# A change to a kernel

A Trainium2 kernel in Tile for eight cores. Each change is traced through the code before it is run; then its result is given, and at the end why.

## The inputs

From the reference program:

~~~python
D_MODEL = 1024
BATCH = 1
SEQ = 256
DEPTH = 2
N_MEM = 256
POOL_WINDOWS = (2, 4, 8, 16)
N_POOL_GROUPS = 4
POOL_WIDTH = D_MODEL // 2
POOL_GROUP = POOL_WIDTH // N_POOL_GROUPS
CONV_WIDTH = D_MODEL // 2
CONV_K = 3
N_XHEADS = 4
XHEAD_DIM = D_MODEL // N_XHEADS
D_FF = 2816
N_EXPERTS = 8
TOP_K = 2
D_FF_EXPERT = 3584
EPS = 1e-6
N_DENSE = (DEPTH + 1) // 2
N_MOE = DEPTH // 2
IN_WIDTH = POOL_WIDTH + 3 * CONV_WIDTH + 2 * D_MODEL
kernel_name = "hybrid_pool_shortconv_xattn_moe"
_drawn_inputs = setup_float32
def setup_float32(seed: int = 0) -> dict:
    key = jax.random.key(0)
    ks = jax.random.split(key, 32)
    f32 = jnp.float32
    def nrm(k, shape, fan_in):
        return jax.random.normal(k, shape, f32) * (fan_in ** -0.5)
    def gain(k, shape):
        return 1.0 + 0.05 * jax.random.normal(k, shape, f32)
    return {
        "x": jax.random.normal(ks[0], (BATCH, SEQ, D_MODEL), f32),
        "mem": jax.random.normal(ks[1], (BATCH, N_MEM, D_MODEL), f32),
        "g_mix": gain(ks[2], (DEPTH, D_MODEL)),
        "w_in": nrm(ks[3], (DEPTH, D_MODEL, IN_WIDTH), D_MODEL),
        "w_pool_group": nrm(ks[4], (DEPTH, N_POOL_GROUPS, POOL_GROUP, POOL_GROUP), POOL_GROUP),
        "pool_scale": gain(ks[5], (DEPTH, POOL_WIDTH)),
        "w_pool_out": nrm(ks[6], (DEPTH, POOL_WIDTH, D_MODEL), POOL_WIDTH),
        "conv_w": nrm(ks[7], (DEPTH, CONV_K, CONV_WIDTH), CONV_K),
        "w_conv_out": nrm(ks[8], (DEPTH, CONV_WIDTH, D_MODEL), CONV_WIDTH),
        "w_mix_out": nrm(ks[9], (DEPTH, D_MODEL, D_MODEL), D_MODEL),
        "g_xattn": gain(ks[10], (DEPTH, D_MODEL)),
        "g_mem": gain(ks[11], (DEPTH, D_MODEL)),
        "w_xq": nrm(ks[12], (DEPTH, D_MODEL, D_MODEL), D_MODEL),
        "w_xk": nrm(ks[13], (DEPTH, D_MODEL, D_MODEL), D_MODEL),
        "w_xv": nrm(ks[14], (DEPTH, D_MODEL, D_MODEL), D_MODEL),
        "w_xo": nrm(ks[15], (DEPTH, D_MODEL, D_MODEL), D_MODEL),
        "g_ffn": gain(ks[16], (DEPTH, D_MODEL)),
        "w_ff_gate": nrm(ks[17], (N_DENSE, D_MODEL, D_FF), D_MODEL),
        "w_ff_up": nrm(ks[18], (N_DENSE, D_MODEL, D_FF), D_MODEL),
        "w_ff_down": nrm(ks[19], (N_DENSE, D_FF, D_MODEL), D_FF),
        "w_router": nrm(ks[20], (N_MOE, D_MODEL, N_EXPERTS), D_MODEL),
        "w_e_gate": nrm(ks[21], (N_MOE, N_EXPERTS, D_MODEL, D_FF_EXPERT), D_MODEL),
        "w_e_up": nrm(ks[22], (N_MOE, N_EXPERTS, D_MODEL, D_FF_EXPERT), D_MODEL),
        "w_e_down": nrm(ks[23], (N_MOE, N_EXPERTS, D_FF_EXPERT, D_MODEL), D_FF_EXPERT),
        "g_final": gain(ks[24], (D_MODEL,)),
    }
def setup_float32(seed=0):
    import zlib
    import numpy as np
    out = dict(_drawn_inputs(seed))
    spreads = {}
    factors = {'g_xattn': 3.273, 'g_mem': 2.887}
    for name, (base, spread) in spreads.items():
        noise = np.random.default_rng([zlib.crc32(name.encode()), seed]).standard_normal(out[name].shape)
        drawn = base * np.exp(spread * noise) if base else spread * noise
        out[name] = __import__('jax').numpy.asarray(drawn.astype(out[name].dtype))
    for name, factor in factors.items():
        out[name] = (out[name] * factor).astype(out[name].dtype)
    return out
def setup_inputs():
    return {k: jnp.asarray(v).astype(jnp.bfloat16) for k, v in setup_float32(0).items()}
~~~

## The kernel

This version passes the check below. Parts that the changes do not touch are left out, as marked.

~~~python
import numpy as np
import ml_dtypes
import concourse.bass as bass
from concourse import mybir
BF = mybir.dt.bfloat16
F16 = mybir.dt.float16
F32 = mybir.dt.float32
I32 = mybir.dt.int32
ACT = mybir.ActivationFunctionType
ALU = mybir.AluOpType
AX = mybir.AxisListType
E8 = ("core_a", "core_b", "hbm")
EPS = 1e-6
CAPS = (88, 56, 56, 56)
ALL8 = [list(range(8))]
SBUF_BYTES = 212960
def input_shard_spec():
    return {
        "x": (None, None, E8),
        "g_mix": (None, E8),
        "g_xattn": (None, E8),
        "w_pool_out": (None, None, E8),
# ... lines 23 to 31 left out
        "w_ff_down": (None, E8, None),
        "w_router": (None, E8, None),
        "w_e_gate": (None, E8, None, None),
        "w_e_up": (None, E8, None, None),
        "w_e_down": (None, E8, None, None),
    }
def const_tables():
    bf = ml_dtypes.bfloat16
    ident = np.eye(128, dtype=np.float32)
    tri = (np.arange(128)[:, None] < np.arange(128)[None, :]).astype(np.float32)
    i = np.arange(128)
    gq = (i[:, None] % 32 == i[None, :] % 32).astype(np.float32)
    iota = np.broadcast_to(np.arange(256, dtype=np.float32), (128, 256))
    shared = np.concatenate([ident, tri, gq, iota], axis=1).astype(bf)
    band = np.zeros((8, 128, 2, 256), np.float32)
    t = np.arange(256)
    for r in range(8):
        w = 2 ** (r // 2 + 1)
        m = ((t[:, None] <= t[None, :]) & (t[:, None] > t[None, :] - w)) / np.minimum(t[None, :] + 1, w)
        m = m - np.eye(256)
        band[r] = m.reshape(2, 128, 256).transpose(1, 0, 2)
    own = np.full((8, 128, 2), -1.0, np.float32)
    onehot = np.zeros((8, 128, 8), np.float32)
    for r in range(8):
        for j in range(32):
            own[r, 32 * (r % 4) + j, r // 4] = 128 + j
        onehot[r, :, r] = 1.0
    row16 = np.broadcast_to((112.0 + i % 16)[None, :, None], (8, 128, 1))
    per = np.concatenate([band.reshape(8, 128, 512), own, onehot, row16], axis=2).astype(bf)
    return shared, per
class Packer:
    def __init__(self, pool):
        self.pool = pool
        self.used = []
        self.n = 0
        self.cache = {}
    def place(self, nbytes, p0, p1):
        nbytes = (nbytes + 31) // 32 * 32
        busy = sorted((o, o + s) for o, s, a, b in self.used if a <= p1 and b >= p0)
        off = 0
        for lo, hi in busy:
# ... lines 73 to 78 left out
    def tile(self, shape, dt, p0, p1, name, off=None):
# ... lines 80 to 86 left out
        return self.pool.tile(shape, dt, name=f"{name}_{self.n}", offset=off)
def kernel(tc, ins, outs):
    with tc.manual_schedule():
        kernel_body(tc, ins, outs)
def kernel_body(tc, ins, outs):
    nc = tc.nc
    V, S, G, PE = nc.vector, nc.scalar, nc.gpsimd, nc.tensor
    shared_np, per_np = const_tables()
    shared_d = nc.inline_tensor(shared_np, name="shared_tab")
    per_d = nc.inline_tensor(per_np, name="percore_tab")
    pid_s = nc.sync.partition_id()
    pid_pe = nc.tensor.partition_id()
    pid_v = nc.vector.partition_id()
    with tc.sbuf_pool(name="sb", bufs=1) as sb, tc.psum_pool(name="ps", bufs=7) as psp:
        pk = Packer(sb)
        T = pk.tile
        def bank(name, dt=F32):
            return psp.tile([128, 512 if dt == F32 else 1024], dt, name=name, tag="bank")
        def warm(n):
            wp = bank("warm_ps")
            for _ in range(n):
                PE.matmul(wp[:], wsrc[0][:, 0:128], wsrc[0][:, 0:512], start=True, stop=True)
        wrm = T([128, 512], BF, 0, 0, "wrm")
        G.memset(wrm[:], 0.0)
        wsrc = [wrm]
        def mm(out, lhsT, rhs, start, stop):
            return PE.matmul(out, lhsT, rhs, start=start, stop=stop)
        plan = [((2, "x"), 3), ((3, "x"), 3), ((4, "x"), 4), ((4, "c"), 3), ((4, "m"), 2), ((5, "x"), 3), ((5, "s"), 2), ((6, "k"), 23)]
        chunk_phase = [key[0] for key, n in plan for _ in range(n)]
        assert len(chunk_phase) == 43
        chunk_off = [pk.place(2048 if c in (38, 42) else 4096, ph, 9) for c, ph in enumerate(chunk_phase)]
        for nm, sz, p0 in (("eactm", 28 * 88 * 2, 7), ("eacto", 28 * 56 * 2, 7), ("opart", 4096, 6), ("hgm", 8 * 88 * 2, 6), ("hgo", 8 * 56 * 2, 6)):
            p1 = {"eactm": 9, "eacto": 9, "opart": 10, "hgm": 7, "hgo": 7}[nm]
# ... lines 120 to 125 left out
        gate = [None]
        def after(inst):
            gate[0] = inst
        def load(out, in_):
            i = nc.sync.dma_start(out=out, in_=in_)
            if gate[0] is not None:
                tc.add_manual_dep(i.ins, gate[0].ins.name, mybir.DependencyInfo(mybir.DependencyClass.Sync, mybir.DependencyReason.DATA), reason="pace")
                gate[0] = None
            return i
        def load_chunk():
            c = next_chunk[0]
            next_chunk[0] += 1
            if c < 28:
                i, w, src, nm = (c // 2, wgc, eg, "wg") if c % 2 == 0 else (c // 2, wuc, eu, "wu")
                w[i] = T([128, 8, 256], BF, 0, 0, f"{nm}{i}", off=chunk_off[c])
                load(w[i][:], src[:, :, 256 * i : 256 * i + 256])
            else:
                i = c - 28
                if i < 7:
                    nf, f0, nn, n0 = 4, 4 * i, 512, 0
                else:
                    j, f0, nn = (i - 7) % 4, 8 * ((i - 7) % 4), 256
                    nf, n0 = 8 if j < 3 else 4, 512 + 256 * ((i - 7) // 4)
                wdc[i] = T([128, nf, nn], BF, 0, 0, f"wd{i}", off=chunk_off[c])
                load(wdc[i][:], ed[:, f0 : f0 + nf, n0 : n0 + nn])
        def moe_loads(key):
            for k, n in plan:
                if k == key:
                    for _ in range(n):
                        load_chunk()
        xo = T([128, 2, 128], BF, 0, 0, "xo")
        nc.scalar.dma_start(out=xo[:], in_=ins["x"][0].rearrange("(p j) c -> p j c", j=2))
        tab = T([128, 640], BF, 0, 10, "tab")
        nc.scalar.dma_start(out=tab[:], in_=shared_d[:, :])
        ident, tri, gq, iota = tab[:, 0:128], tab[:, 128:256], tab[:, 256:384], tab[:, 384:640]
        gall_bf = T([128, 6], BF, 0, 6, "gall_bf")
        with nc.allow_non_contiguous_dma(reason="small vectors"):
            nc.scalar.dma_start(out=gall_bf[:, 0:2], in_=ins["g_mix"][:, :].rearrange("l p -> p l"))
        per = T([128, 523], BF, 0, 10, "per")
        band = per[:, 0:512].rearrange("p (a t) -> p a t", a=2)
        own_bf, onehot, row16 = per[:, 512:514], per[:, 514:522], per[:, 522:523]
        gme_bf = T([128, 2, 8], BF, 0, 4, "gme_bf")
        gf1_bf = T([128, 8], BF, 0, 10, "gf1_bf")
        psc_bf = T([128, 2, 4], BF, 0, 4, "psc_bf")
        cw_bf = T([128, 6], BF, 0, 4, "cw_bf")
        wr_bf = T([128, 8], BF, 0, 10, "wr_bf")
        gfin = T([128, 256], BF, 0, 10, "gfin")
        def win_load(l, w):
            src = ins["w_in"][l]
            a = src[:, 0:2048].rearrange("(p k) (s c) -> p k s c", k=8, s=4)
            b = src[:, 2048:4096].rearrange("(p k) (s c) -> p k s c", k=8, s=2)
            for s in (1, 3, 0, 2):
                load(w[:, :, 64 * s : 64 * s + 64], a[:, :, s, bass.ds(pid_s * 64, 64)])
            yield
            for s in range(2):
                load(w[:, :, 256 + 128 * s : 384 + 128 * s], b[:, :, s, bass.ds(pid_s * 128, 128)])
                yield
        win0 = T([128, 8, 512], BF, 0, 1, "win0")
        with nc.allow_non_contiguous_dma(reason="small vectors"):
            wl0 = win_load(0, win0)
            next(wl0)
            nc.scalar.dma_start(out=psc_bf[:], in_=ins["pool_scale"][:, :].rearrange("l (g p) -> p l g", p=128))
            nc.scalar.dma_start(out=cw_bf[64:128, :].rearrange("p (l k) -> p l k", l=2), in_=ins["conv_w"][:, :, :].rearrange("l k c -> c l k"))
        def small_vecs():
            with nc.allow_non_contiguous_dma(reason="small vectors"):
                load(gall_bf[:, 2:4], ins["g_xattn"][:, :].rearrange("l p -> p l"))
                load(gme_bf[:], ins["g_mem"][:, :].rearrange("l (p k) -> p l k", k=8))
                load(gall_bf[:, 4:6], ins["g_ffn"][:, bass.ds(pid_s * 128, 128)].rearrange("l p -> p l"))
        def late_vecs():
            with nc.allow_non_contiguous_dma(reason="small vectors"):
                load(gf1_bf[:], ins["g_ffn"][1].rearrange("(k p) -> p k", p=128))
                load(wr_bf[:], ins["w_router"][0])
                gf2 = ins["g_final"].rearrange("(o q f) -> o q f", o=1, q=4)
                for q in range(4):
                    load(gfin[32 * q : 32 * q + 32, :], gf2[0, q : q + 1].to_broadcast([32, 256]))
        ident16t = T([128, 128], F16, 0, 6, "ident16")
        V.tensor_copy(out=ident16t[:], in_=ident)
        ident16 = ident16t[:]
        ones = T([128, 128], BF, 0, 10, "ones")
        V.memset(ones[:], 1.0)
        mhalf2 = T([128, 2], F32, 0, 10, "mhalf2")
        G.memset(mhalf2[:], -0.5)
        onesf = T([128, 1], F32, 0, 10, "onesf")
        V.memset(onesf[:], 1.0)
        wpo, wcv, wmx, wgp = [], [], [], []
        def pool_load(l):
            d = T([128, 4, 128], BF, 0, 4, f"wgp{l}")
            load(d[:], ins["w_pool_group"][l].rearrange("g c d -> c g d"))
            a = T([128, 4, 128], BF, 0, 4, f"wpo{l}")
            load(a[:], ins["w_pool_out"][l].rearrange("(g p) c -> p g c", p=128))
            wpo.append(a), wgp.append(d)
        def conv_load(l):
            b = T([128, 4, 128], BF, 0, 4, f"wcv{l}")
            load(b[:], ins["w_conv_out"][l].rearrange("(p k) c -> p k c", k=4))
            wcv.append(b)
        def mix_load(l):
            c = T([128, 8, 128], BF, 0, 4, f"wmx{l}")
            load(c[:], ins["w_mix_out"][l].rearrange("(p k) c -> p k c", k=8))
            wmx.append(c)
# ... lines 225 to 229 left out
        def load_k(l):
            load(wk[l][:], ins["w_xk"][l].rearrange("(p k) c -> p k c", k=8))
        def load_q(l):
            load(wq[l][:], ins["w_xq"][l].rearrange("(p k) c -> p k c", k=8))
        def load_mem():
            load(mt0[:], ins["mem"][0].rearrange("(t p) d -> p t d", p=128))
        def load_vo():
            load(wv[:], ins["w_xv"][0].rearrange("(p k) c -> p k c", k=8))
            load(wo[:], ins["w_xo"][0].rearrange("(a p) n -> p a n", p=128))
        NS = 34
# ... lines 240 to 243 left out
        xT = [T([128, 8, 256], F16, 0, 5 + 5 * i, f"xT{i}") for i in range(2)]
# ... lines 245 to 249 left out
        bufs = [vwr, ag_p, ag_c, ag_m, xT[0], xT[1], sst[0], sst[1], ag_s, rcv, xl]
        with tc.collective(replica_groups=ALL8, shared_outs=[b[:] for b in bufs], sems=NS) as cc:
            sem_i = [0]
            def xchg(out, in_, acquire, **kw):
                s = cc.sems[sem_i[0]]
                sem_i[0] += 1
                inc = cc.remote_dma_broadcast_einops(out, in_, remote_sem=s, **kw)
                cc.wait_inc(s, inc, acquire=[acquire])
            def rstd_pow(out, ss):
                V.tensor_scalar(out, ss, 1.0 / 1024, EPS, op0=ALU.mult, op1=ALU.add)
                n = out.shape[-1]
                G.tensor_tensor(out=out, in0=out, in1=mhalf2[:, 0:n], op=ALU.pow)
            ghalf = T([128, 6], F32, 0, 6, "ghalf")
            gall = T([128, 6], F32, 0, 6, "gall")
            V.tensor_copy(out=gall[:, 0:2], in_=gall_bf[:, 0:2])
            xc = T([128, 256], F32, 0, 10, "xc")
            warm(7)
            pt = bank("xo_ps", BF)
            for j in range(2):
                PE.transpose(pt[:, 128 * j : 128 * j + 128], xo[:, j, :], ident)
            V.tensor_copy(out=xc[:].rearrange("c (p j) -> c j p", j=2), in_=pt[:, 0:256].rearrange("c (j p) -> c j p", j=2))
            xcg = T([128, 256], F32, 0, 5, "xcg")
            def pre_x(gcol):
                V.tensor_scalar(xcg[:], xc[:], gall[:, gcol : gcol + 1], None, op0=ALU.mult)
            def send_x(i, gcol, upd=None, half=False, mid=None):
                xb = T([128, 256], F16, 0, 5, "xb")
                sq = T([128, 256], BF, 0, 5, "sqx")
                sp = T([128, 2], F32, 0, 5, "sp")
                if upd is None:
                    V.tensor_scalar(xb[:], xc[:], gall[:, gcol : gcol + 1], None, op0=ALU.mult)
                else:
                    g = ghalf if half else gall
                    V.scalar_tensor_tensor(out=xb[:], in0=upd, scalar=g[:, gcol : gcol + 1], in1=xcg[:], op0=ALU.mult, op1=ALU.add)
                xchg(xT[i][:], xb[:], xT[i][:], repeat="R (a k) f -> S (R a) k f", sizes={"a": 16, "k": 8})
                if upd is not None:
                    V.scalar_tensor_tensor(out=xc[:], in0=upd, scalar=0.5 if half else 1.0, in1=xc[:], op0=ALU.mult, op1=ALU.add)
                if upd is None:
                    V.tensor_tensor(out=sq[:], in0=xc[:], in1=xc[:], op=ALU.mult)
                    warm(4)
                else:
                    S.activation(out=sq[:], in_=xc[:], func=ACT.Square)
                    mid() if mid else warm(3)
                ps = bank("ss_ps")
                for t in range(2):
                    mm(ps[:, t : t + 1], sq[:, 128 * t : 128 * t + 128], ones[:, 0:1], True, True)
                last = V.tensor_copy(out=sp[:], in_=ps[:, 0:2])
                xchg(sst[i][:], sp[:], sst[i][:], repeat="R p t -> S p R t")
                return last
            def norm_cols(i):
                rc = T([128, 2], F32, 0, 5, f"rc{i}")
                V.tensor_reduce(out=rc[:], in_=sst[i][:].rearrange("p r t -> p t r"), axis=AX.X, op=ALU.add)
                rstd_pow(rc[:], rc[:])
                return rc
            onesff = T([128, 128], F32, 0, 4, "onesff")
            V.memset(onesff[:], 1.0)
            def norm_diag(rc):
                dg = T([128, 2, 128], F32, 0, 4, "dg")
                for t in range(2):
                    V.tensor_scalar(dg[:, t, :], ident, rc[:, t : t + 1], None, op0=ALU.mult)
                return dg
            def norm_rows(dg, sq):
                prb = bank("rb_ps")
                for t in range(2):
                    mm(prb[:, 128 * t : 128 * t + 128], onesff[:], dg[:, t, :], True, True)
                rb = T([128, 256], F32, 0, 4, "rb")
                rb2 = T([128, 256], F32, 0, 4, "rb2")
                if sq:
                    S.activation(out=rb2[64:128, :], in_=prb[64:128, 0:256], func=ACT.Square)
                S.copy(out=rb[:], in_=prb[:, 0:256])
                return rb, rb2
            after(send_x(0, 0))
            load(per[:], per_d[bass.ds(pid_s, 1)].rearrange("o p f -> (o p) f"))
            next(wl0), next(wl0)
            pool_load(0)
            conv_load(0)
            small_vecs()
            Fp, dgc = [], []
            wgTs = [None, None]
            def prep_mix_a(l):
                wgT = T([128, 4, 128], F16, 0, 3, "wgT")
                pt = bank("wgT_ps", BF)
                for g in range(4):
                    PE.transpose(pt[:, 128 * g : 128 * g + 128], wgp[l][:, g, :], ident)
                V.tensor_tensor(out=wgT[:], in0=pt[:, 0:512].rearrange("p (g c) -> p g c", g=4), in1=psc_bf[:, l, :].unsqueeze(2).to_broadcast([128, 4, 128]), op=ALU.mult)
                wgTs[l] = wgT
            def prep_mix_b(l):
                pf = bank("F_ps")
                for g in range(4):
                    for k in range(4):
                        lhs = wgTs[l][:, g, :].rearrange("p (i k) -> p k i", k=4)[:, k, :]
                        mm(pf[32 * g : 32 * g + 32, 128 * k : 128 * k + 128], lhs, wpo[l][:, g, :], True, True)
                f = T([128, 4, 128], F16, 0, 4, f"F{l}")
                S.copy(out=f[:].rearrange("p k c -> p (k c)"), in_=pf[:])
                Fp.append(f)
            def prep_dgc(l):
                d = T([128, 3, 64], F16, 0, 4, f"dgc{l}")
                V.tensor_tensor(out=d[64:128], in0=ident[64:128, 64:128].unsqueeze(1).to_broadcast([64, 3, 64]), in1=cw_bf[64:128, 3 * l : 3 * l + 3].unsqueeze(2).to_broadcast([64, 3, 64]), op=ALU.mult)
                dgc.append(d)
            prep_dgc(0), prep_dgc(1)
            memT = T([128, 2, 8, 256], F16, 0, 4, "memT")
            Mt = [T([128, 8, 256], F16, 0, 5, f"M{l}") for l in range(2)]
            mss = T([128, 2], F32, 0, 1, "mss")
            mr = T([128, 2], F32, 0, 1, "mr")
            mj = T([128, 1024], BF, 0, 1, "mj")
            rbm = T([128, 256], F32, 0, 4, "rbm")
            memps = []
            gme = T([128, 2, 8], F32, 0, 4, "gme")
            def prep_mem_stats():
                for t in range(2):
                    S.activation(out=mj[:], in_=mt0[:, t, :], func=ACT.Square, accum_out=mss[:, t : t + 1])
            def prep_mem():
                for kh in range(2):
                    pt = bank("mT_ps", BF)
                    pv = pt[:].rearrange("p (k c) -> p k c", k=4)
                    memps.append(pv)
                    for k in range(4):
                        for t in range(2):
                            PE.transpose(pv[:, k, 128 * t : 128 * t + 128], mt0[:, t, :].rearrange("p (d k) -> p k d", k=8)[:, 4 * kh + k, :], ident)
                warm(4)
                V.tensor_tensor(out=memT[:, 0, 0:4, :], in0=memps[0], in1=gme_bf[:, 0, 0:4].unsqueeze(2).to_broadcast([128, 4, 256]), op=ALU.mult)
                for k in range(4):
                    S.activation(out=memT[:, 0, 4 + k, :], in_=memps[1][:, k, :], func=ACT.Copy, scale=gme[:, 0, 4 + k : 5 + k])
            def prep_mem_diag():
                rstd_pow(mr[:], mss[:])
                dg = T([128, 2, 128], F32, 0, 4, "dgm")
                for t in range(2):
                    V.tensor_scalar(dg[:, t, :], ident, mr[:, t : t + 1], None, op0=ALU.mult)
                return dg
            def prep_mem_rows(dg):
                prb = bank("rbm_ps")
                for t in range(2):
                    mm(prb[:, 128 * t : 128 * t + 128], onesff[:], dg[:, t, :], True, True)
                S.copy(out=rbm[:], in_=prb[:, 0:256])
            def prep_mem1():
                V.tensor_tensor(out=memT[:, 1, 0:4, :], in0=memps[0], in1=gme_bf[:, 1, 0:4].unsqueeze(2).to_broadcast([128, 4, 256]), op=ALU.mult)
                for k in range(4):
                    S.activation(out=memT[:, 1, 4 + k, :], in_=memps[1][:, k, :], func=ACT.Copy, scale=gme[:, 1, 4 + k : 5 + k])
# ... lines 387 to 397 left out
            def prep_k_mm(l):
                pt = bank("kT_ps")
                for c in range(2):
                    for k in range(8):
                        mm(pt[:, 256 * c : 256 * c + 256], wk[l][:, k, 128 * c : 128 * c + 128], memT[:, l, k, :], k == 0, k == 7)
                return pt
            def prep_k_ev(pt):
                V.tensor_tensor(out=kT[:], in0=pt[:].rearrange("p (c m) -> p c m", c=2), in1=rbm[:].unsqueeze(1).to_broadcast([128, 2, 256]), op=ALU.mult)
            def prep_M(l):
# ... lines 407 to 416 left out
            def prep_V():
                pt = bank("vT_ps")
                for c in range(2):
                    for k in range(8):
                        mm(pt[:, 256 * c : 256 * c + 256], wv[:, k, 128 * c : 128 * c + 128], memT[:, bass.ds(pid_pe % 2, 1), k, :].rearrange("p o m -> p (o m)"), k == 0, k == 7)
                vT = T([128, 2, 256], F16, 0, 2, "vT")
                V.tensor_tensor(out=vT[:], in0=pt[:].rearrange("p (c m) -> p c m", c=2), in1=rbm[:].unsqueeze(1).to_broadcast([128, 2, 256]), op=ALU.mult)
                return vT
# ... lines 425 to 437 left out
            def seq(*fs):
                def run(i):
                    after(i)
                    for f in fs:
                        f()
                return run
            hooks = {
                (1, "p"): lambda i: None,
                (1, "c"): seq(lambda: mix_load(0), load_mem, lambda: load_k(0)),
                (1, "m"): seq(lambda: load_q(0), lambda: load(wv[:], ins["w_xv"][0].rearrange("(p k) c -> p k c", k=8))),
                (2, "s"): lambda i: None,
                (3, "f"): seq(lambda: next(wl1), lambda: next(wl1), lambda: moe_loads((3, "f"))),
                (4, "p"): lambda i: None,
                (4, "c"): seq(lambda: moe_loads((4, "c"))),
                (4, "m"): seq(lambda: moe_loads((4, "m"))),
                (5, "s"): seq(lambda: moe_loads((5, "s"))),
            }
            def mixer(l, xt, ri, ph, win, nxt, fill_g=None, fill_c=None, fill_m=None, fill_x=None):
                rc = norm_cols(ri)
                dg = norm_diag(rc)
                hi = slice(64, 128)
                pc = bank("c_ps")
                pv = bank("v_ps")
                for dst, o, col in ((pc, 0, 64), (pv, 0, 192)):
                    for k in range(8):
                        mm(dst[hi, o : o + 256], win[:, k, col : col + 64], xt[:, k, :], k == 0, k == 7)
                c1 = T([128, 256], F32, ph, ph, "c1")
                S.copy(out=c1[hi, :], in_=pc[hi, 0:256])
                rb, rb2 = norm_rows(dg, True)
                pu = bank("u_ps")
                for t in range(2):
                    for k in range(8):
                        mm(pu[:, 64 * t : 64 * t + 64], xt[:, k, 128 * t : 128 * t + 128], win[:, k, 0:64], k == 0, k == 7)
                u = T([128, 2, 64], F16, ph, ph, "u")
                for t in range(2):
                    S.activation(out=u[:, t, :], in_=pu[:, 64 * t : 64 * t + 64], func=ACT.Copy, scale=rc[:, t : t + 1])
                V.tensor_tensor(out=c1[hi, :], in0=c1[hi, :], in1=pv[hi, 0:256], op=ALU.mult)
                zz = T([128, 258], F16, ph, ph, "zz")
                G.memset(zz[64:128, 0:2], 0.0)
                V.tensor_tensor(out=zz[hi, 2:258], in0=c1[hi, :], in1=rb2[hi, :], op=ALU.mult)
                for k in range(8):
                    mm(pc[hi, 256:512], win[:, k, 128:192], xt[:, k, :], k == 0, k == 7)
                pp = bank("p_ps")
                mm(pp[0:64, 0:256], u[:, 0, :], band[:, 0, :], True, False)
                mm(pp[0:64, 128:256], u[:, 1, :], band[:, 1, 128:256], False, True)
                pb = T([128, 256], F16, ph, ph, "pb")
                i_p = S.copy(out=pb[0:64, :], in_=pp[0:64, 0:256])
                xchg(ag_p[:], pb[0:64, :], ag_p[:], repeat="R (a k) f -> S (R a) k f", sizes={"a": 16, "k": 4})
                hooks[ph, "p"](i_p)
                b1 = T([128, 256], F32, ph, ph, "b1")
                V.tensor_tensor(out=b1[hi, :], in0=pc[hi, 256:512], in1=rb[hi, :], op=ALU.mult)
                po = bank("co_ps")
# ... lines 490 to 530 left out
                return send_x(*nxt, upd=px[:, 0:256], half=True, mid=fill_x)
            def attention(l, xt, ri, ph, fill_e=None, fill_s=None, rc=None):
                rc = rc or norm_cols(ri)
                st = T([128, 8], F32, ph, ph, "st")
# ... lines 535 to 564 left out
                return po[:, 0:256]
            def ffn(xt, ri, ph):
                dg = norm_diag(norm_cols(ri))
                act = T([128, 3, 256], BF, ph, ph, "act")
# ... lines 569 to 584 left out
                def fd(s2, i):
                    w = 128 if i < 2 else 96
                    for j in range(2):
                        s = 2 * s2 + j
                        mm(pds[s2][:, 256 * j : 256 * j + 256], wfd[0:w, i, 128 * s : 128 * s + 128], act[0:w, i, :], i == 0 and j == 0, i == 2 and j == 1)
# ... lines 590 to 599 left out
                xchg(rcv[:], part[:], rcv[:], rearrange="R p S f -> S p R f")
                hooks[ph, "f"](i_f)
                prep_mix_a(1)
                prep_mix_b(1)
                prep_k_ev(prep_k_mm(1))
                ps = bank("fs_ps")
                for r in range(8):
                    mm(ps[:, 0:256], ident, rcv[:, r, :], r == 0, r == 7)
                us = T([128, 256], F32, ph, ph, "us")
                V.tensor_tensor(out=us[:], in0=ps[:, 0:256], in1=rb[:], op=ALU.mult)
                return us[:]
            wsrc[0] = tab
            warm(6)
            def fill_c0():
                V.tensor_copy(out=gall[:, 2:6], in_=gall_bf[:, 2:6])
                V.tensor_scalar(ghalf[:, 2:4], gall[:, 2:4], 0.5, None, op0=ALU.mult)
                pre_x(2)
                V.tensor_copy(out=gme[:], in_=gme_bf[:])
                prep_mix_b(0)
            dgm, kps = [], []
            def fill_m0():
                prep_mem()
                dgm.append(prep_mem_diag())
            def fill_x0():
                prep_mem_rows(dgm[0])
                kps.append(prep_k_mm(0))
                prep_mem1()
            after(mixer(0, xT[0], 0, 1, win0, (1, 2), fill_g=lambda: prep_mix_a(0), fill_c=fill_c0, fill_m=fill_m0, fill_x=fill_x0))
            load(wo[:], ins["w_xo"][0].rearrange("(a p) n -> p a n", p=128))
            wfg = T([128, 8, 352], BF, 2, 3, "wfg")
            wfu = T([128, 8, 352], BF, 2, 3, "wfu")
            wfd = T([128, 3, 1024], BF, 2, 3, "wfd")
            load(wfg[:], ins["w_ff_gate"][0].rearrange("(p k) c -> p k c", k=8))
            load(wfu[:], ins["w_ff_up"][0].rearrange("(p k) c -> p k c", k=8))
            moe_loads((2, "x"))
            prep_k_ev(kps[0])
# ... lines 636 to 638 left out
            def send_vw(vT):
                after(prep_VW(vT))
                pre_x(4)
                load(wfd[:, 0:2, :], ins["w_ff_down"][0, 0:256, :].rearrange("(i p) n -> p i n", p=128))
                load(wfd[0:96, 2, :], ins["w_ff_down"][0, 256:352, :])
                moe_loads((2, "v"))
# ... lines 645 to 717 left out
            def late_routing():
                sm = T([128, 2, 6], F32, 6, 6, "sm")
                cnt = T([128, 1], I32, 6, 9, "cnt")
                pp = bank("cnt_ps")
                sel8 = T([128, 2, 8], BF, 6, 6, "sel8")
                V.tensor_tensor(out=sel8[:], in0=sl[:, :, 0:8], in1=top[:, :, 1:2].to_broadcast([128, 2, 8]), op=ALU.is_ge)
                mm(pp[:, 0:8], ones[:], sel8[:, 0, :], True, False)
                mm(pp[:, 0:8], ones[:], sel8[:, 1, :], False, True)
                cmax = T([128, 1], F32, 6, 6, "cmax")
                V.tensor_reduce(out=cmax[:], in_=pp[:, 0:8], axis=AX.X, op=ALU.max)
                V.tensor_copy(out=cnt[:], in_=cmax[:])
                V.tensor_tensor(out=sm[:, :, 0:1], in0=top[:, :, 1:2], in1=top[:, :, 0:1], op=ALU.subtract)
                V.tensor_tensor(out=sm[:, :, 1:2], in0=mye[:, :, 0:1], in1=top[:, :, 0:1], op=ALU.subtract)
                V.tensor_tensor(out=sm[:, :, 0:2], in0=sm[:, :, 0:2], in1=rs[:].unsqueeze(2).to_broadcast([128, 2, 2]), op=ALU.mult)
                S.activation(out=sm[:, :, 2:4], in_=sm[:, :, 0:2], func=ACT.Exp)
                V.tensor_scalar(sm[:, :, 4:5], sm[:, :, 2:3], 1.0, None, op0=ALU.add)
                V.reciprocal(out=sm[:, :, 5:6], in_=sm[:, :, 4:5])
                V.tensor_tensor(out=sm[:, :, 3:4], in0=sm[:, :, 3:4], in1=sm[:, :, 5:6], op=ALU.mult)
                V.tensor_tensor(out=sm[:, :, 3:4], in0=sm[:, :, 3:4], in1=selb[:].unsqueeze(2), op=ALU.mult)
                for t in range(2):
                    V.tensor_scalar(Pg[:, t, :], iota, pos[:, t : t + 1], sm[:, t, 3:4], op0=ALU.is_equal, op1=ALU.mult)
                    V.tensor_scalar(Psel[:, t, CAPS[0] :], iota[:, CAPS[0] :], pos[:, t : t + 1], srs[:, t : t + 1], op0=ALU.is_equal, op1=ALU.mult)
                return cnt
            gf1 = T([128, 8], F32, 6, 9, "gf1")
            V.tensor_copy(out=gf1[:], in_=gf1_bf[:])
            opart = T([128, 4, 2, 256], BF, 6, 10, "opart")
            cnt = []
            def gather(ip):
                n = CAPS[ip]
                o0 = sum(CAPS[:ip])
                sl_ = slice(o0, o0 + n)
                tag = "m" if ip == 0 else "o"
                hg = T([128, 8, n], F16, 6, 7, f"hg{tag}")
                for h in range(2):
                    pg = bank("hg_ps")
                    for j in range(4):
                        k = 4 * h + j
                        for t in range(2):
                            mm(pg[:, n * j : n * j + n], xkb[:, k, t, :], Psel[:, t, sl_], t == 0, t == 1)
                    V.tensor_tensor(out=hg[:, 4 * h : 4 * h + 4, :], in0=pg[:, 0 : 4 * n].rearrange("p (j n) -> p j n", j=4), in1=gf1[:, 4 * h : 4 * h + 4].unsqueeze(2).to_broadcast([128, 4, n]), op=ALU.mult)
                return hg
# ... lines 759 to 788 left out
            def down_mm(ip, q, act, py, fs):
                n = CAPS[ip]
                for f in fs:
                    if q < 2:
                        w = wdc[f // 4][:, f % 4, 256 * q : 256 * q + 256]
                    else:
                        w = wdc[7 + 4 * (q - 2) + f // 8][:, f % 8, :]
                    mm(py[0:n, 0:256], act[:, f, :], w, f == 0, f == 27)
            def down_y(ip, py):
                n = CAPS[ip]
                y = T([128, 256], BF, 9, 9, "yo")
                S.copy(out=y[0:n, :], in_=py[0:n, 0:256])
                return y
# ... lines 802 to 816 left out
                def ws(py, nb, f, w):
                    for b in range(nb):
                        mm(py[:, n * b : n * b + n], w[:, 128 * b : 128 * b + 128], act[:, f, :], f == 0 and b == 0, f == 27 and b == nb - 1)
                def flip(yT, nb, y):
                    pt = bank("yt_ps", BF)
                    for b in range(nb):
                        PE.transpose(pt[0:n, 128 * b : 128 * b + 128], yT[:, b, :], ident)
                    for b in range(0, nb, 2):
                        cp = S.copy if b == 0 else V.tensor_copy
                        cp(out=y[0:n, 128 * b : 128 * b + 256], in_=pt[0:n, 128 * b : 128 * b + 256])
# ... lines 827 to 853 left out
            def overflow(ip):
                hg = gather(ip)
                pgT = gate_rows(ip)
                act = gate_up(ip, hg)
                for q in range(4):
                    py = bank("y_ps")
                    down_mm(ip, q, act, py, range(28))
                    scatter(ip, q, down_y(ip, py), pgT)
            pgTm = []
            hg = gather(0)
            cnt.append(late_routing())
            ownv = T([128, 2], F32, 6, 9, "ownv")
            V.tensor_copy(out=ownv[:], in_=own_bf)
            ownsel = T([128, 2, 256], F16, 6, 9, "ownsel")
            for t in range(2):
                V.tensor_scalar(ownsel[:, t, :], iota, ownv[:, t : t + 1], None, op0=ALU.is_equal)
            gqf = T([128, 128], F32, 6, 10, "gqf")
            V.tensor_copy(out=gqf[:], in_=gq)
            def residual():
                pf = psp.tile([128, 512], F32, name="fin_ps", tag="fin", bufs=1)
                for q in range(4):
                    for t in range(2):
                        o = 32 * q
                        mm(pf[:, 0:256].rearrange("p (r c) -> p r c", r=2), ownsel[:, t, 128 - o : 256 - o], xkb[:, 2 * q : 2 * q + 2, t, :], q == 0 and t == 0, False)
                return pf
            def to_owners(q0, q1):
                xchg(rcq[:, q0:q1], opart[:, q0:q1], rcq[:, q0:q1], rearrange="R (S p) q t f -> S (R p) q t f")
            r16 = T([128, 1], F32, 6, 9, "r16")
            V.tensor_copy(out=r16[:], in_=row16)
            sum16 = T([128, 240], BF, 6, 10, "sum16")
            V.tensor_scalar(sum16[:], iota[:, 0:240], r16[:], None, op0=ALU.is_equal)
            epst = T([128, 1], F32, 6, 10, "epst")
            V.memset(epst[:], EPS)
            def sum_parts(pf, q0, q1):
                for q in range(q0, q1):
                    for t in range(2):
                        o = 112 - 32 * q - 16 * t
                        mm(pf[:, 0:256], sum16[:, o : o + 128], rcq[:, q, t, :], False, q == 3 and t == 1)
            def final_norm(pf, oall):
                fj = T([128, 256], F32, 9, 10, "fj")
# ... lines 894 to 911 left out
            def mid():
                pgTm.append(gate_rows(0))
                pfs.append(residual())
# ... lines 915 to 933 left out
~~~

## The check

Each version is built for the chip and then run in the instruction-level simulator with its race detector on. The run must end, and the outputs must be finite and agree with the reference within bounds. A version can fail by a data race, a semaphore race, a deadlock, NaN or inf, wrong values, a read of memory that it has not written, or a refusal by the build. The simulator fills memory that was never written with NaN and refuses most reads of bytes that still belong to an earlier tile. Tile gives a tile its slot at its first write; tiles of one tag take their slots in the order in which the code first writes them, while other ready work may be reordered; a deadlock over slots is found when the kernel is built.

## Change 1, to the kernel above

~~~diff
--- before.py
+++ after.py
@@ -35,30 +35,19 @@
         "w_e_up": (None, E8, None, None),
         "w_e_down": (None, E8, None, None),
     }
-def const_tables():
-    bf = ml_dtypes.bfloat16
-    ident = np.eye(128, dtype=np.float32)
-    tri = (np.arange(128)[:, None] < np.arange(128)[None, :]).astype(np.float32)
+def const_table():
     i = np.arange(128)
-    gq = (i[:, None] % 32 == i[None, :] % 32).astype(np.float32)
-    iota = np.broadcast_to(np.arange(256, dtype=np.float32), (128, 256))
-    shared = np.concatenate([ident, tri, gq, iota], axis=1).astype(bf)
-    band = np.zeros((8, 128, 2, 256), np.float32)
-    t = np.arange(256)
+    per = np.zeros((8, 128, 14), np.float32)
     for r in range(8):
-        w = 2 ** (r // 2 + 1)
-        m = ((t[:, None] <= t[None, :]) & (t[:, None] > t[None, :] - w)) / np.minimum(t[None, :] + 1, w)
-        m = m - np.eye(256)
-        band[r] = m.reshape(2, 128, 256).transpose(1, 0, 2)
-    own = np.full((8, 128, 2), -1.0, np.float32)
-    onehot = np.zeros((8, 128, 8), np.float32)
-    for r in range(8):
+        per[r, :, 0:2] = -1.0
         for j in range(32):
-            own[r, 32 * (r % 4) + j, r // 4] = 128 + j
-        onehot[r, :, r] = 1.0
-    row16 = np.broadcast_to((112.0 + i % 16)[None, :, None], (8, 128, 1))
-    per = np.concatenate([band.reshape(8, 128, 512), own, onehot, row16], axis=2).astype(bf)
-    return shared, per
+            per[r, 32 * (r % 4) + j, r // 4] = 128 + j
+        per[r, :, 2 + r] = 1.0
+        per[r, :, 10] = 112.0 + i % 16
+        per[r, :, 11] = i % 32
+        per[r, :, 12] = 2.0 ** (r // 2 + 1)
+        per[r, :, 13] = 0.5 ** (r // 2 + 1)
+    return per.astype(ml_dtypes.bfloat16)
 class Packer:
     def __init__(self, pool):
         self.pool = pool
@@ -91,9 +80,7 @@
 def kernel_body(tc, ins, outs):
     nc = tc.nc
     V, S, G, PE = nc.vector, nc.scalar, nc.gpsimd, nc.tensor
-    shared_np, per_np = const_tables()
-    shared_d = nc.inline_tensor(shared_np, name="shared_tab")
-    per_d = nc.inline_tensor(per_np, name="percore_tab")
+    per_d = nc.inline_tensor(const_table(), name="percore_tab")
     pid_s = nc.sync.partition_id()
     pid_pe = nc.tensor.partition_id()
     pid_v = nc.vector.partition_id()
@@ -106,8 +93,8 @@
             wp = bank("warm_ps")
             for _ in range(n):
                 PE.matmul(wp[:], wsrc[0][:, 0:128], wsrc[0][:, 0:512], start=True, stop=True)
-        wrm = T([128, 512], BF, 0, 0, "wrm")
-        G.memset(wrm[:], 0.0)
+        wrm = T([128, 512], BF, 0, 1, "wrm")
+        V.memset(wrm[:], 0.0)
         wsrc = [wrm]
         def mm(out, lhsT, rhs, start, stop):
             return PE.matmul(out, lhsT, rhs, start=start, stop=stop)
@@ -155,19 +142,26 @@
                         load_chunk()
         xo = T([128, 2, 128], BF, 0, 0, "xo")
         nc.scalar.dma_start(out=xo[:], in_=ins["x"][0].rearrange("(p j) c -> p j c", j=2))
+        dif = T([128, 256], F32, 0, 1, "dif")
+        G.iota(dif[:], pattern=[[1, 256]], base=0, channel_multiplier=-1, allow_small_or_imprecise_dtypes=True)
         tab = T([128, 640], BF, 0, 10, "tab")
-        nc.scalar.dma_start(out=tab[:], in_=shared_d[:, :])
         ident, tri, gq, iota = tab[:, 0:128], tab[:, 128:256], tab[:, 256:384], tab[:, 384:640]
+        G.iota(iota, pattern=[[1, 256]], base=0, channel_multiplier=0, allow_small_or_imprecise_dtypes=True)
+        col32 = T([128, 128], BF, 0, 1, "col32")
+        G.iota(col32[:], pattern=[[0, 4], [1, 32]], base=0, channel_multiplier=0, allow_small_or_imprecise_dtypes=True)
         gall_bf = T([128, 6], BF, 0, 6, "gall_bf")
+        cw_bf = T([128, 6], BF, 0, 4, "cw_bf")
         with nc.allow_non_contiguous_dma(reason="small vectors"):
             nc.scalar.dma_start(out=gall_bf[:, 0:2], in_=ins["g_mix"][:, :].rearrange("l p -> p l"))
-        per = T([128, 523], BF, 0, 10, "per")
-        band = per[:, 0:512].rearrange("p (a t) -> p a t", a=2)
-        own_bf, onehot, row16 = per[:, 512:514], per[:, 514:522], per[:, 522:523]
+        per = T([128, 14], BF, 0, 10, "per")
+        vr = T([16, 128], BF, 0, 1, "vr")
+        perf = T([128, 14], F32, 0, 10, "perf")
+        own, onehot, row16 = perf[:, 0:2], perf[:, 2:10], perf[:, 10:11]
+        vec = T([128, 16], F32, 0, 10, "vec")
+        gf1 = vec[:, 8:16]
+        V.tensor_scalar(ident, dif[:, 0:128], 0.0, None, op0=ALU.is_equal)
+        bandt = T([128, 384], F16, 0, 4, "band")
         gme_bf = T([128, 2, 8], BF, 0, 4, "gme_bf")
-        gf1_bf = T([128, 8], BF, 0, 10, "gf1_bf")
-        psc_bf = T([128, 2, 4], BF, 0, 4, "psc_bf")
-        cw_bf = T([128, 6], BF, 0, 4, "cw_bf")
         wr_bf = T([128, 8], BF, 0, 10, "wr_bf")
         gfin = T([128, 256], BF, 0, 10, "gfin")
         def win_load(l, w):
@@ -175,6 +169,8 @@
             a = src[:, 0:2048].rearrange("(p k) (s c) -> p k s c", k=8, s=4)
             b = src[:, 2048:4096].rearrange("(p k) (s c) -> p k s c", k=8, s=2)
             for s in (1, 3, 0, 2):
+                if l == 0 and s == 0:
+                    load(per[:], per_d[bass.ds(pid_s, 1)].rearrange("o p f -> (o p) f"))
                 load(w[:, :, 64 * s : 64 * s + 64], a[:, :, s, bass.ds(pid_s * 64, 64)])
             yield
             for s in range(2):
@@ -184,16 +180,16 @@
         with nc.allow_non_contiguous_dma(reason="small vectors"):
             wl0 = win_load(0, win0)
             next(wl0)
-            nc.scalar.dma_start(out=psc_bf[:], in_=ins["pool_scale"][:, :].rearrange("l (g p) -> p l g", p=128))
             nc.scalar.dma_start(out=cw_bf[64:128, :].rearrange("p (l k) -> p l k", l=2), in_=ins["conv_w"][:, :, :].rearrange("l k c -> c l k"))
+            load(vr[0:8, :], ins["pool_scale"][:, :].rearrange("l (g p) -> (l g) p", p=128))
+            load(vr[8:16, :], ins["g_ffn"][1].rearrange("(k p) -> k p", p=128))
         def small_vecs():
             with nc.allow_non_contiguous_dma(reason="small vectors"):
                 load(gall_bf[:, 2:4], ins["g_xattn"][:, :].rearrange("l p -> p l"))
+                load(gall_bf[:, 4:6], ins["g_ffn"][:, bass.ds(pid_s * 128, 128)].rearrange("l p -> p l"))
                 load(gme_bf[:], ins["g_mem"][:, :].rearrange("l (p k) -> p l k", k=8))
-                load(gall_bf[:, 4:6], ins["g_ffn"][:, bass.ds(pid_s * 128, 128)].rearrange("l p -> p l"))
         def late_vecs():
             with nc.allow_non_contiguous_dma(reason="small vectors"):
-                load(gf1_bf[:], ins["g_ffn"][1].rearrange("(k p) -> p k", p=128))
                 load(wr_bf[:], ins["w_router"][0])
                 gf2 = ins["g_final"].rearrange("(o q f) -> o q f", o=1, q=4)
                 for q in range(4):
@@ -207,6 +203,8 @@
         G.memset(mhalf2[:], -0.5)
         onesf = T([128, 1], F32, 0, 10, "onesf")
         V.memset(onesf[:], 1.0)
+        thd = T([128, 1], F32, 0, 0, "thd")
+        S.activation(out=thd[:], in_=onesf[:], func=ACT.Tanh)
         wpo, wcv, wmx, wgp = [], [], [], []
         def pool_load(l):
             d = T([128, 4, 128], BF, 0, 4, f"wgp{l}")
@@ -263,11 +261,32 @@
             gall = T([128, 6], F32, 0, 6, "gall")
             V.tensor_copy(out=gall[:, 0:2], in_=gall_bf[:, 0:2])
             xc = T([128, 256], F32, 0, 10, "xc")
-            warm(7)
+            warm(3)
             pt = bank("xo_ps", BF)
             for j in range(2):
                 PE.transpose(pt[:, 128 * j : 128 * j + 128], xo[:, j, :], ident)
+            warm(2)
             V.tensor_copy(out=xc[:].rearrange("c (p j) -> c j p", j=2), in_=pt[:, 0:256].rearrange("c (j p) -> c j p", j=2))
+            def tables():
+                V.tensor_copy(out=perf[:], in_=per[:])
+                w, wi = perf[:, 12:13], perf[:, 13:14]
+                m = T([128, 256], F32, 0, 0, "bm")
+                V.tensor_scalar(m[:], dif[:], 0.0, wi, op0=ALU.is_ge, op1=ALU.mult)
+                V.scalar_tensor_tensor(out=m[:], in0=dif[:], scalar=w, in1=m[:], op0=ALU.is_lt, op1=ALU.mult)
+                V.tensor_tensor(out=bandt[:, 256:384], in0=m[:, 0:128], in1=ident, op=ALU.subtract)
+                inv = T([128, 16], F32, 0, 0, "inv")
+                V.tensor_scalar(inv[:], iota[:, 0:16], 1.0, w, op0=ALU.add, op1=ALU.min)
+                V.reciprocal(out=inv[:], in_=inv[:])
+                V.scalar_tensor_tensor(out=m[:, 0:16], in0=inv[:], scalar=w, in1=m[:, 0:16], op0=ALU.mult, op1=ALU.mult)
+                V.tensor_tensor(out=bandt[:, 0:128], in0=m[:, 0:128], in1=ident, op=ALU.subtract)
+                V.tensor_copy(out=bandt[:, 128:256], in_=m[:, 128:256])
+            def vectors():
+                pt = bank("vec_ps", BF)
+                PE.transpose(pt[:, 0:16], vr[:, :], tab[0:16, 0:16])
+                V.tensor_copy(out=vec[:], in_=pt[:, 0:16])
+            def tables2():
+                V.tensor_scalar(tri, dif[:, 0:128], 0.0, None, op0=ALU.is_gt)
+                V.tensor_scalar(gq, col32[:], perf[:, 11:12], None, op0=ALU.is_equal)
             xcg = T([128, 256], F32, 0, 5, "xcg")
             def pre_x(gcol):
                 V.tensor_scalar(xcg[:], xc[:], gall[:, gcol : gcol + 1], None, op0=ALU.mult)
@@ -284,15 +303,14 @@
                 if upd is not None:
                     V.scalar_tensor_tensor(out=xc[:], in0=upd, scalar=0.5 if half else 1.0, in1=xc[:], op0=ALU.mult, op1=ALU.add)
                 if upd is None:
-                    V.tensor_tensor(out=sq[:], in0=xc[:], in1=xc[:], op=ALU.mult)
-                    warm(4)
+                    S.activation(out=sq[:], in_=xc[:], func=ACT.Square)
                 else:
                     S.activation(out=sq[:], in_=xc[:], func=ACT.Square)
                     mid() if mid else warm(3)
                 ps = bank("ss_ps")
                 for t in range(2):
                     mm(ps[:, t : t + 1], sq[:, 128 * t : 128 * t + 128], ones[:, 0:1], True, True)
-                last = V.tensor_copy(out=sp[:], in_=ps[:, 0:2])
+                last = (S.copy if upd is None else V.tensor_copy)(out=sp[:], in_=ps[:, 0:2])
                 xchg(sst[i][:], sp[:], sst[i][:], repeat="R p t -> S p R t")
                 return last
             def norm_cols(i):
@@ -318,7 +336,7 @@
                 S.copy(out=rb[:], in_=prb[:, 0:256])
                 return rb, rb2
             after(send_x(0, 0))
-            load(per[:], per_d[bass.ds(pid_s, 1)].rearrange("o p f -> (o p) f"))
+            tables()
             next(wl0), next(wl0)
             pool_load(0)
             conv_load(0)
@@ -330,7 +348,7 @@
                 pt = bank("wgT_ps", BF)
                 for g in range(4):
                     PE.transpose(pt[:, 128 * g : 128 * g + 128], wgp[l][:, g, :], ident)
-                V.tensor_tensor(out=wgT[:], in0=pt[:, 0:512].rearrange("p (g c) -> p g c", g=4), in1=psc_bf[:, l, :].unsqueeze(2).to_broadcast([128, 4, 128]), op=ALU.mult)
+                V.tensor_tensor(out=wgT[:], in0=pt[:, 0:512].rearrange("p (g c) -> p g c", g=4), in1=vec[:, 4 * l : 4 * l + 4].unsqueeze(2).to_broadcast([128, 4, 128]), op=ALU.mult)
                 wgTs[l] = wgT
             def prep_mix_b(l):
                 pf = bank("F_ps")
@@ -345,7 +363,6 @@
                 d = T([128, 3, 64], F16, 0, 4, f"dgc{l}")
                 V.tensor_tensor(out=d[64:128], in0=ident[64:128, 64:128].unsqueeze(1).to_broadcast([64, 3, 64]), in1=cw_bf[64:128, 3 * l : 3 * l + 3].unsqueeze(2).to_broadcast([64, 3, 64]), op=ALU.mult)
                 dgc.append(d)
-            prep_dgc(0), prep_dgc(1)
             memT = T([128, 2, 8, 256], F16, 0, 4, "memT")
             Mt = [T([128, 8, 256], F16, 0, 5, f"M{l}") for l in range(2)]
             mss = T([128, 2], F32, 0, 1, "mss")
@@ -452,9 +469,11 @@
                 (4, "m"): seq(lambda: moe_loads((4, "m"))),
                 (5, "s"): seq(lambda: moe_loads((5, "s"))),
             }
-            def mixer(l, xt, ri, ph, win, nxt, fill_g=None, fill_c=None, fill_m=None, fill_x=None):
+            def mixer(l, xt, ri, ph, win, nxt, fill_g=None, fill_c=None, fill_m=None, fill_x=None, fill_n=None):
                 rc = norm_cols(ri)
                 dg = norm_diag(rc)
+                if fill_n:
+                    fill_n()
                 hi = slice(64, 128)
                 pc = bank("c_ps")
                 pv = bank("v_ps")
@@ -478,8 +497,8 @@
                 for k in range(8):
                     mm(pc[hi, 256:512], win[:, k, 128:192], xt[:, k, :], k == 0, k == 7)
                 pp = bank("p_ps")
-                mm(pp[0:64, 0:256], u[:, 0, :], band[:, 0, :], True, False)
-                mm(pp[0:64, 128:256], u[:, 1, :], band[:, 1, 128:256], False, True)
+                mm(pp[0:64, 0:256], u[:, 0, :], bandt[:, 0:256], True, False)
+                mm(pp[0:64, 128:256], u[:, 1, :], bandt[:, 256:384], False, True)
                 pb = T([128, 256], F16, ph, ph, "pb")
                 i_p = S.copy(out=pb[0:64, :], in_=pp[0:64, 0:256])
                 xchg(ag_p[:], pb[0:64, :], ag_p[:], repeat="R (a k) f -> S (R a) k f", sizes={"a": 16, "k": 4})
@@ -608,9 +627,9 @@
                 us = T([128, 256], F32, ph, ph, "us")
                 V.tensor_tensor(out=us[:], in0=ps[:, 0:256], in1=rb[:], op=ALU.mult)
                 return us[:]
-            wsrc[0] = tab
-            warm(6)
+            warm(5)
             def fill_c0():
+                prep_dgc(1)
                 V.tensor_copy(out=gall[:, 2:6], in_=gall_bf[:, 2:6])
                 V.tensor_scalar(ghalf[:, 2:4], gall[:, 2:4], 0.5, None, op0=ALU.mult)
                 pre_x(2)
@@ -619,12 +638,14 @@
             dgm, kps = [], []
             def fill_m0():
                 prep_mem()
+                tables2()
+                wsrc[0] = tab
                 dgm.append(prep_mem_diag())
             def fill_x0():
                 prep_mem_rows(dgm[0])
                 kps.append(prep_k_mm(0))
                 prep_mem1()
-            after(mixer(0, xT[0], 0, 1, win0, (1, 2), fill_g=lambda: prep_mix_a(0), fill_c=fill_c0, fill_m=fill_m0, fill_x=fill_x0))
+            after(mixer(0, xT[0], 0, 1, win0, (1, 2), fill_g=lambda: (vectors(), prep_mix_a(0)), fill_c=fill_c0, fill_m=fill_m0, fill_x=fill_x0, fill_n=lambda: prep_dgc(0)))
             load(wo[:], ins["w_xo"][0].rearrange("(a p) n -> p a n", p=128))
             wfg = T([128, 8, 352], BF, 2, 3, "wfg")
             wfu = T([128, 8, 352], BF, 2, 3, "wfu")
@@ -738,8 +759,6 @@
                     V.tensor_scalar(Pg[:, t, :], iota, pos[:, t : t + 1], sm[:, t, 3:4], op0=ALU.is_equal, op1=ALU.mult)
                     V.tensor_scalar(Psel[:, t, CAPS[0] :], iota[:, CAPS[0] :], pos[:, t : t + 1], srs[:, t : t + 1], op0=ALU.is_equal, op1=ALU.mult)
                 return cnt
-            gf1 = T([128, 8], F32, 6, 9, "gf1")
-            V.tensor_copy(out=gf1[:], in_=gf1_bf[:])
             opart = T([128, 4, 2, 256], BF, 6, 10, "opart")
             cnt = []
             def gather(ip):
@@ -862,11 +881,9 @@
             pgTm = []
             hg = gather(0)
             cnt.append(late_routing())
-            ownv = T([128, 2], F32, 6, 9, "ownv")
-            V.tensor_copy(out=ownv[:], in_=own_bf)
             ownsel = T([128, 2, 256], F16, 6, 9, "ownsel")
             for t in range(2):
-                V.tensor_scalar(ownsel[:, t, :], iota, ownv[:, t : t + 1], None, op0=ALU.is_equal)
+                V.tensor_scalar(ownsel[:, t, :], iota, own[:, t : t + 1], None, op0=ALU.is_equal)
             gqf = T([128, 128], F32, 6, 10, "gqf")
             V.tensor_copy(out=gqf[:], in_=gq)
             def residual():
@@ -878,10 +895,8 @@
                 return pf
             def to_owners(q0, q1):
                 xchg(rcq[:, q0:q1], opart[:, q0:q1], rcq[:, q0:q1], rearrange="R (S p) q t f -> S (R p) q t f")
-            r16 = T([128, 1], F32, 6, 9, "r16")
-            V.tensor_copy(out=r16[:], in_=row16)
             sum16 = T([128, 240], BF, 6, 10, "sum16")
-            V.tensor_scalar(sum16[:], iota[:, 0:240], r16[:], None, op0=ALU.is_equal)
+            V.tensor_scalar(sum16[:], iota[:, 0:240], row16, None, op0=ALU.is_equal)
             epst = T([128, 1], F32, 6, 10, "epst")
             V.memset(epst[:], EPS)
             def sum_parts(pf, q0, q1):
~~~

### Trace

1. The diff in order.
 - `const_tables` becomes `const_table`: one bf16 array [8,128,14]; the shared table goes.
 - `wrm` lives in phases 0..1 and is zeroed on V instead of G.
 - G iotas write `dif` (F32 [128,256]), `iota` (in `tab`) and `col32`; the DMA into `tab` goes; V writes `ident`.
 - `per` shrinks to [128,14]; new `vr` [16,128], `perf`, `vec`, `bandt` (F16 [128,384]); `gf1_bf`, `psc_bf` go; `cw_bf` is only declared earlier.
 - The load of `per` moves into `win_load`; two loads fill `vr`; `small_vecs` swaps two loads.
 - `thd` takes a Tanh of `onesf`.
 - Warm counts change; `tables`, `vectors`, `tables2` are added; the first `send_x` squares and copies on S.
 - `prep_dgc` moves into `fill_n` and `fill_c0`; the pool matmuls read `bandt`; `wsrc[0] = tab` moves to `fill_m0`.
 - `gf1`, `own`, `row16` become slices of `vec` and `perf`.

2. Per-core columns. Columns 0:2 hold -1 or 128+j (at most 159), 2:10 the one-hot, 10 is 112 + i%16, 11 is i%32, 12 is w = 2^(r//2+1) and 13 is 1/w. For r=0, w=2; for r=5, w=8; for r=7, w=16, as in the old loop. All are exact in bf16. The slices `perf[:, 0:2]`, `perf[:, 2:10]`, `perf[:, 10:11]` match the columns.

3. Who writes `per` before `tables` copies it? `next(wl0)` runs the s loop over (1, 3, 0, 2), and at s=0 with l=0 it issues `load(per[:], ...)`. Both `per` and `per_d` are named before that. For l=1 the condition is false, so there is no second write. `tables()` comes later in the code, and Tile orders the V read behind the DMA's completion. The gate left by `after(send_x(0, 0))` now falls on the first load of the next `next(wl0)`, which only paces it.

4. Is `tab` fully written before each read? `ident` is `dif[:, 0:128]` equal to 0.0, and with base 0, multiplier -1 and pattern [1,256], `dif[p, j]` = j - p, so ones fall at j = p. This stands before `ident16t` and before the `xo` transposes. `iota` is 0..255, exact in bf16. `tri` needs p < j, which is `dif` > 0. `gq` needs j%32 == p%32: `col32` repeats 0..31 four times through `[[0, 4], [1, 32]]`, 128 values, and is compared with column 11. Both are written in `tables2`, inside `fill_m0`, before the routing that uses them.

5. The warm matmuls read columns 0:512 of their source. Would `tab` be read while `tri` and `gq` are still NaN? `wsrc[0] = tab` now follows `tables2()` in `fill_m0`; the earlier `warm(5)` and the `warm(4)` inside `prep_mem` still use `wrm`, all zeroed by `V.memset(wrm[:], 0.0)`. `wrm` is held through phase 1, the phase of that mixer, so the longer use is covered by the longer lifetime.

6. The band by hand. `m` = (dif >= 0)·(1/w), then (dif < w)·m: 1/w where 0 <= t-s < w. For the second half, s = 128+p and t = 128+j, so t-s = j-p and min(t+1, w) = w; `bandt[:, 256:384]` = m[:, 0:128] - ident is right and is taken before m is altered. For the first half, columns 0..15 need 1/min(t+1, w). With w=16, t=0: iota+1 = 1, min 1, reciprocal 1, times 16, times 1/16 gives 1. At t=7 it gives 1/8; at t=15, 1/16. With w=2, t=1 and above give 1/2. Columns 128:256 carry no diagonal for s < 128, so the plain copy is right. All 384 columns are written.

7. Reading it: `bandt[:, 0:256]` into pp columns 0..255, then `bandt[:, 256:384]` into 128..255, matching the old `band[:, 0, :]` and `band[:, 1, 128:256]`. Rounding is to F16 rather than bf16, so 1/3 gets closer. `u` is F16 also. `bandt` lives 0..4, which covers the mixers of phases 1 and 4.

8. In-place vector work: does `out=m` with `in1=m` damage unread elements? The Trainium skill (VectorE: DVE Perf Modes) gives the two-port split only to single-source ops, and its hazard concerns partial overlap. Here each output element sits on its own input element; the reciprocal of `inv` is likewise exact overlap. Back-to-back dependence on V is Tile's to order with semaphores.

9. `vr`. `(l g) p` of [2,512] gives row 4l+g, and rows 8..15 are g_ffn[1] in blocks of 128. All 16 rows and 128 columns are written. `PE.transpose(pt[:, 0:16], vr[:, :], tab[0:16, 0:16])` has a [16,128] input and a 16×16 identity, giving [128,16] in a bf16 bank, even count, unit step. So `vec[p, 4l+g]` = pool_scale[l, 128g+p] and `vec[p, 8+k]` = g_ffn[1, 128k+p], as the old `psc_bf` and `gf1` held. The call `(vectors(), prep_mix_a(0))` writes `vec` before the first use, and `vec` lives to phase 10 for `prep_mix_a(1)` and `gather`.

10. Does the new `vec_ps` block the seven banks? It is released by the V copy directly after its transpose. Printed holders before it are c, v, rb, u, p, co; rb and u have their evacuations in the printed code before `pp`, and pc and pv have theirs before `po`. The call point of `fill_g` is in left-out lines of `mixer`. The long holders `memps` and `kps` start only in `fill_m0` and `fill_x0`, so the number of banks taken between them and their release is not raised. No cycle shows.

11. `dgc` order: `fill_n` appends layer 0 straight after `norm_diag`, and `fill_c0` appends layer 1, so the indices hold. Reads of `ident[64:128, 64:128]` and `cw_bf[64:128, ...]` touch written parts only. The consumers of dgc are in left-out lines of `mixer`; that `fill_n` precedes all its matmuls settles layer 0.

12. Lifetimes of the short tiles. `bm` and `inv` are phase 0 and used only in `tables()`, before the mixer writes any phase 1 tile. `dif` and `col32` are last read in `tables2` in phase 1, their last phase. `thd` is written from `onesf`, memset one line before, and has no reader.

13. First `send_x`: S squares `xc` into `sq` (256 columns), PE sums, S copies `ps[:, 0:2]` to `sp`. ScalarE may read PSUM (the Trainium skill, PSUM — Partial Sum Buffer). `last` is still one instruction, so `after` keeps its handle. The dropped warm call carried no data.

14. Legality: iotas run on G into SBUF only, a job the Trainium skill assigns to GPSIMD; the imprecise-dtype flag is given for the bf16 and F32 outputs. Scalar pointers are F32 [128,1], starting in quadrant 0 like the tensors. Phase 1 grows by about 2.5 KiB; the total cannot be formed, since much packing is left out. Uses of `onehot`, now F32, lie in left-out lines.

15. Weighing: no fault stands. The riskiest new access is the warm matmul reading `tab[:, 0:512]` now that no DMA fills it; `tables2()` before `wsrc[0] = tab` closes it. What remains open is builder acceptance of the iota patterns and unseen users of the renamed tiles. The forecast is that the version passes.

Verdict before the run: it passes the check (chance of passing: 83 in 100).

### Result

The version passed the check.

## Why change 1 passed

A near version deadlocked:

~~~text
concourse.bass_interp.DeadlockException: Deadlock detected!
Tile zz_70_305 (needed by I-306, InstMemset from kernel.py::491) is waiting for a slot of tag 'offset=1280 bytes=544 bufs=1 align_bytes=32' of pool 'sb' (bufs=1); live tiles on the bytes of that tag's free slots: dif_3_111.
Tile pb_71_319 (needed by I-320, InstTensorCopy from kernel.py::499) is waiting for a slot of tag 'offset=1824 bytes=512 bufs=1 align_bytes=32' of pool 'sb' (bufs=1); live tiles on the bytes of that tag's free slots: dif_3_111.
If tiles on the same bytes must be live at the same time, give one of them other bytes, for example with offset= or a larger ring window.
[cut]
~~~

From that version to this one (the hunks that bear on the fault; 12 others are left out):

~~~diff
--- before.py
+++ after.py
@@ -142,12 +143,11 @@
         xo = T([128, 2, 128], BF, 0, 0, "xo")
         nc.scalar.dma_start(out=xo[:], in_=ins["x"][0].rearrange("(p j) c -> p j c", j=2))
-        dif = T([128, 256], F32, 0, 0, "dif")
+        dif = T([128, 256], F32, 0, 1, "dif")
         G.iota(dif[:], pattern=[[1, 256]], base=0, channel_multiplier=-1, allow_small_or_imprecise_dtypes=True)
         tab = T([128, 640], BF, 0, 10, "tab")
         ident, tri, gq, iota = tab[:, 0:128], tab[:, 128:256], tab[:, 256:384], tab[:, 384:640]
         G.iota(iota, pattern=[[1, 256]], base=0, channel_multiplier=0, allow_small_or_imprecise_dtypes=True)
-        col32 = T([128, 128], BF, 0, 0, "col32")
+        col32 = T([128, 128], BF, 0, 1, "col32")
         G.iota(col32[:], pattern=[[0, 4], [1, 32]], base=0, channel_multiplier=0, allow_small_or_imprecise_dtypes=True)
-        G.memset(wrm[:], 0.0)
         gall_bf = T([128, 6], BF, 0, 6, "gall_bf")
         cw_bf = T([128, 6], BF, 0, 4, "cw_bf")
@@ -624,7 +628,7 @@
                 V.tensor_tensor(out=us[:], in0=ps[:, 0:256], in1=rb[:], op=ALU.mult)
                 return us[:]
-            wsrc[0] = tab
-            warm(6)
+            warm(5)
             def fill_c0():
+                prep_dgc(1)
                 V.tensor_copy(out=gall[:, 2:6], in_=gall_bf[:, 2:6])
                 V.tensor_scalar(ghalf[:, 2:4], gall[:, 2:4], 0.5, None, op0=ALU.mult)
@@ -636,4 +640,5 @@
                 prep_mem()
                 tables2()
+                wsrc[0] = tab
                 dgm.append(prep_mem_diag())
             def fill_x0():
~~~

The easiest place to break is the life of `dif`. It is written in phase 0, but its last read is `V.tensor_scalar(tri, dif[:, 0:128], ...)` in `tables2`, called from `fill_m0` inside the phase 1 mixer. `dif = T([128, 256], F32, 0, 1, "dif")` keeps its 1,024 bytes away from every phase 1 tile.

The near version declared it `0, 0`, so the packer could give its bytes to phase 1. The message names the result: `zz_70_305` (bytes 1280 to 1823) and `pb_71_319` (1824 to 2335) both wait for `dif_3_111`. `zz` and `pb` are first written in the printed part of `mixer`, which holds no call of `fill_m`; that call can only stand in the left-out lines after `po`. So `zz` waits for the release of `dif`. That release follows the `tri` write, which comes later on V than the write of `zz[hi, 2:258]` on V. The release therefore waits for `zz` as well.

`col32`, read by the next line of `tables2`, gets the same `0, 1`. Tile found the cycle while building, so no program reached a chip.

The trace in hindsight. The forecast was right. Step 12 decided it: `dif` and `col32` "last read in `tables2` in phase 1, their last phase".

Step 14's "Phase 1 grows by about 2.5 KiB" is somewhat high. The four tiles that now reach phase 1 (`wrm`, `dif`, `col32`, `vr`) come to 2,560 bytes, but `per` and the small tables shrink by a net 192, leaving 2,368.

Step 5's NaN question was also real. The near version set `wsrc[0] = tab` before `warm(6)`, with `tri` and `gq` unwritten. The deadlock hid that (not run), and the passing version does not have it.

Step 10 rested on left-out lines for the place of `fill_g`; step 11 did for the consumers of `dgc`. The pass settles step 15's doubt about the iota patterns and step 14's about the space total.

To carry over. When the last reader of a tile moves into a later phase, as `tables2` did with `dif`, check that the phases declared for every tile it reads reach that phase.
